# A change to a kernel

A Trainium2 kernel in Tile. Each change is traced through the code before it is run; then its result is given, and at the end why.

## The inputs

From the reference program:

~~~python
D_MODEL = 1024
BATCH = 1
SEQ = 512
DEPTH = 4
DEC_BATCH = 8
DEC_SEQ = 1
PAST_LEN = 1024
PAGE_SIZE = 128
N_MIXERS = 4
N_REPEAT = DEPTH // N_MIXERS
P_DIM = 256
EPS = 1e-6
A_HEADS = 8
A_DK = 128
A_DV = 256
A_WIDTH = A_HEADS * A_DV
A_CHUNK = 128
A_IN = 2 * A_HEADS * A_DK + 3 * A_WIDTH + 2 * A_HEADS
F_BIAS = 3.0
B_WIDTH = 2 * D_MODEL
CONV_W = 3
C_HEADS = 8
C_DH = 128
C_WIDTH = C_HEADS * C_DH
C_GROUPS = ((128, 1), (512, 4), (2048, 16))
C_BLOCK = 128
ROPE_DIM = C_DH // 4
ROPE_THETA = 500000.0
C_IN = 3 * len(C_GROUPS) * C_WIDTH + C_WIDTH
D_WIDTH = 2 * D_MODEL
D_WINDOWS = (2, 4, 8, 16)
D_GROUP = D_WIDTH // len(D_WINDOWS)
POOL_STATE = max(D_WINDOWS) - 1
kernel_name = 'hybrid_mlstm_conv_dilated_pool_step'
ATTN_KEYS = tuple(kv + '_w' + str(win) for win, _ in C_GROUPS for kv in ('k', 'v'))
STATE_KEYS = ('mlstm_C', 'mlstm_n', 'mlstm_m', 'conv') + ATTN_KEYS + ('pool',)
~~~

The reference program's inputs, by name, type and shape:

~~~text
x_prompt: float32 [1, 512, 1024]
x_sample: float32 [8, 1, 1024]
state_mlstm_C: float32 [1, 8, 8, 256, 128]
state_mlstm_n: float32 [1, 8, 8, 128]
state_mlstm_m: float32 [1, 8, 8]
state_conv: float32 [1, 8, 2, 2048]
cache_k_w128: float32 [1, 8, 128, 8, 128]
cache_v_w128: float32 [1, 8, 128, 8, 128]
cache_k_w512: float32 [1, 8, 512, 8, 128]
cache_v_w512: float32 [1, 8, 512, 8, 128]
cache_k_w2048: float32 [1, 8, 1024, 8, 128]
cache_v_w2048: float32 [1, 8, 1024, 8, 128]
state_pool: float32 [1, 8, 15, 2048]
p_prompt: float32 [4, 1, 512, 256]
p_sample: float32 [4, 8, 1, 256]
norm_g: float32 [4, 1024]
pe_w: float32 [4, 256, 1024]
pg_w: float32 [4, 1024, 1024]
final_g: float32 [1024]
a_w_in: float32 [1, 1024, 8208]
a_b_if: float32 [1, 16]
a_norm_g: float32 [1, 2048]
a_w_out: float32 [1, 2048, 1024]
b_w_in: float32 [1, 1024, 8192]
b_conv_w: float32 [1, 3, 2048]
b_w_out: float32 [1, 2048, 1024]
c_w_in: float32 [1, 1024, 10240]
c_w_out: float32 [1, 1024, 1024]
d_w_in: float32 [1, 1024, 4096]
d_w_grp: float32 [1, 4, 512, 512]
d_scale: float32 [1, 2048]
d_w_out: float32 [1, 2048, 1024]
~~~

## The kernel

This version passes the check below. Parts that the changes do not touch are left out, as marked.

~~~python
from contextlib import ExitStack
import numpy as np
import concourse.bass as bass
import concourse.tile as tile
from concourse import mybir
F32 = mybir.dt.float32
F32R = mybir.dt.float32r
AF = mybir.ActivationFunctionType
ALU = mybir.AluOpType
AX = mybir.AxisListType
P = 128
NP = 512
NS = 8
T = NP + NS
PARTS = (slice(0, 256), slice(256, T))
BASE = 256
PITCH = T
KD = 8
H = 8
EPS = 1e-6
SCALE = 128.0 ** -0.5
NEG = -1e30
BIG = 1e30
DILS = (1, 4, 16)
NROWS = (128, 128, 64)
# ... lines 26 to 61 stand in the diff
    def step(self):
        while self.gens:
            try:
                next(self.gens[0])
                return
            except StopIteration:
                self.gens.pop(0)
    def tick(self):
        self.credit += self.rate
        while self.credit >= 1:
            self.credit -= 1
            self.step()
    def drain(self):
        while self.gens:
            self.step()
class Gate(Stream):
    def __init__(self, rate):
        super().__init__(rate)
        self.run = []
    def step(self):
        if self.gens:
            self.run.append(self.gens.pop(0))
        for g in list(self.run):
            if next(g, self) is self:
                self.run.remove(g)
class Net:
    def __init__(self, ctx, tc, d):
        self.tc, self.nc, self.d = tc, tc.nc, d
        nc = self.nc
# ... lines 91 to 97 stand in the diff
        self.pa = pool("pa", bufs=4, space=bass.MemoryType.PSUM)
# ... lines 99 to 107 stand in the diff
        self.ident = self.cp.tile([P, P], F32, name="ident")
        self.ones = self.cp.tile([P, P], F32, name="ones")
        nc.vector.memset(self.eps, EPS)
        nc.vector.memset(self.onesd, 1.0 / 1024)
        nc.vector.memset(self.ones, 1.0)
        self.x = [self.xp.tile([P, T], F32, name=f"x{k}") for k in range(KD)]
    def nm(self, s):
        self.n += 1
        return f"{s}_{self.n}"
    def act(self, dt=F32, s="a", pool=None):
        return (pool or self.ap).tile([P, PITCH], dt, tag="a", name=self.nm(s))[:, :T]
    def psum(self):
        return self.pm.tile([P, 1024], F32, tag="mm", name=self.nm("ps"))
    def aux(self):
# ... lines 122 to 152 stand in the diff
    def mm6(self, ps, w, c, a, start, stop, m=P):
        mm = self.nc.tensor.matmul
        wh, wl = w[0][:, c : c + m], w[1][:, c : c + m]
        out = [self.part(ps, j, m) for j in range(2)]
        for j in range(2):
            mm(out[j], wh, a[0][:, PARTS[j]], start=start, stop=False)
        for j in range(2):
# ... lines 160 to 165 stand in the diff
        if isinstance(ps, tuple):
            return ps[j][:m, :n]
        return ps[:m, BASE + PARTS[j].start : BASE + PARTS[j].stop]
    def proj(self, name, *idx, a):
        ps = self.psum()
        n = len(a)
        if a is self.h:
            self.raw, a = self.hraw, list(a)
        for c in range(0, n, 8):
            w = self.weights(name, *idx, *([c // 8] if n > 8 else []))
            for k in range(8):
                self.mm6(ps, w, k * P, a[c + k], c + k == 0, c + k == n - 1)
                if k % 2:
                    self.tick()
        return ps[:, BASE : BASE + T]
    def proj_pair(self, name, a, n):
        ps = self.psum(), self.psum()
        for c in range(0, n, 8):
            w = []
# ... lines 185 to 191 stand in the diff
                        if k % 2:
# ... lines 193 to 199 stand in the diff
    def dot(self, out, a, b, junk):
        self.nc.vector.tensor_tensor_reduce(junk, a, b, 1.0, 0.0, ALU.mult, ALU.add, out)
    def split(self, t, scale=None, pools=(None, None)):
        nc = self.nc
        hi, lo = self.act(F32R, "hi", pools[0]), self.act(F32R, "lo", pools[1])
        if scale is None:
            nc.scalar.activation(hi, t, AF.Copy)
            nc.vector.tensor_sub(lo, t, hi.bitcast(F32))
        else:
            nc.scalar.activation(hi, t, AF.Copy, scale=scale)
            nc.vector.scalar_tensor_tensor(lo, t, scale, hi.bitcast(F32), ALU.mult, ALU.subtract)
        return hi, lo
    def scaled(self, ps, dst=None, scale=1.0, func=AF.Copy):
        nc = self.nc
        dst = self.act() if dst is None else dst
        if not self.raw:
            nc.scalar.activation(dst[:, :T], ps, func, scale=scale)
            return dst
        if self.late is not None:
            nc.scalar.activation(dst[:, :T], ps, AF.Copy, scale=scale)
            self.late.append(lambda: nc.vector.tensor_mul(dst[:, :T], dst[:, :T], self.r))
        elif scale == 1.0:
            nc.vector.tensor_mul(dst[:, :T], ps, self.r)
        else:
            nc.vector.scalar_tensor_tensor(dst[:, :T], ps, scale, self.r, ALU.mult, ALU.mult)
        if func != AF.Copy:
            nc.scalar.activation(dst[:, :T], dst[:, :T], func)
        return dst
    def ready(self, ps):
        return self.scaled(ps) if self.raw else ps
    def square_in(self, j):
        nc = self.nc
        if j == 0:
            self.acc = self.act()
            nc.scalar.activation(self.acc, self.x[0], AF.Square)
        else:
# ... lines 236 to 242 stand in the diff
        acc, r = self.acc, self.r
        def work():
            for _ in range(wait):
                yield
            for j in range(2):
                ps, cols = self.aux(), PARTS[j]
                n = cols.stop - cols.start
                nc.tensor.matmul(ps[:, :n], self.onesd, acc[:, cols], start=True, stop=True)
                nc.scalar.activation(r[:, cols], ps[:, :n], AF.Sqrt, bias=self.eps)
            for cols in PARTS:
                nc.vector.reciprocal(r[:, cols], r[:, cols])
            for rest in self.late:
                rest()
            self.late = None
            if not pace:
# ... lines 258 to 263 stand in the diff
                    yield
                t, hi = self.act(), self.act(F32R, "hi")
                nc.vector.scalar_tensor_tensor(t, self.x[k], self.col(g0 + k), r, ALU.mult, ALU.mult)
                nc.scalar.activation(hi, t, AF.Copy)
                yield
                lo = self.act(F32R, "lo")
                nc.vector.tensor_sub(lo, t, hi.bitcast(F32))
                new.append((hi, lo))
            for _ in range(4):
                yield
            hs[:] = new
            self.hraw = False
# ... lines 276 to 281 stand in the diff
        first = begun or self.proj_pair(name, y, 8 if i == 2 else 16)
        self.pt = [self.act() for _ in range(2)]
        for k in range(2):
            nc.sync.dma_start(self.pt[k], self.d["pT"][i, k])
        for j in range(KD):
            if j in (3, 4):
                self.pt[j - 3] = self.split(self.pt[j - 3])
            if j == 0:
                *_, pair = first
# ... lines 291 to 296 stand in the diff
        hs, we = [], None
        g0 = C_NG + (i + 1) * KD
        for j in range(KD):
            if j % 4 == 0:
                we = self.weights("w_pe", i, j // 4)
            pe = self.aux(), self.aux()
            for k in range(2):
                self.mm6(pe, we, ((j % 4) * 2 + k) * P, self.pt[k], k == 0, k == 1)
            if i == 3 and j == KD - 1:
                return self.final(xs, pe, hs)
            pg = self.proj("w_pg", i, j, a=xs)
            sg = self.act()
            nc.scalar.activation(sg, pg, AF.Sigmoid)
            for u in range(2):
                nc.vector.tensor_mul(sg[:, PARTS[u]], self.part(pe, u), sg[:, PARTS[u]])
            nc.vector.tensor_add(self.x[j], self.x[j], sg)
            if i < 3:
                hs.append(self.split(self.x[j], self.col(g0 + j)))
            else:
# ... lines 316 to 322 stand in the diff
        mm = nc.tensor.matmul
        j, n = KD - 1, T // 5
        w = self.weights("w_pg", 3, j)
        pg = self.psum(), self.psum()
        ms = self.aux()
        x, sg, sq = self.x[j], self.act(), self.act()
        xg.append(self.act())
        ch = lambda t, c: t[:, c * n : (c + 1) * n]
        for u in range(2):
            half, out = PARTS[u], pg[u][:, : PARTS[u].stop - PARTS[u].start]
            for k in range(KD):
                if u and k == 4:
                    for c in range(5):
                        mm(ms[:n, c : c + 1], ch(self.acc, c), self.onesd[:, 0:1], start=c == 0, stop=False)
                wh, wl = (t[:, k * P : (k + 1) * P] for t in w)
                for m, (a, b) in enumerate(((wh, 0), (wh, 1), (wl, 0))):
                    mm(out, a, xs[k][b][:, half], start=k + m == 0, stop=k == j and m == 2)
            nc.scalar.activation(sg[:, half], out, AF.Sigmoid)
            nc.vector.tensor_mul(sg[:, half], self.part(pe, u), sg[:, half])
# ... lines 342 to 345 left out
            nc.scalar.activation(xg[j][:, half], x[:, half], AF.Copy, scale=self.col(C_FG + j))
        rt = self.act()[:n, :5]
        with ExitStack() as st:
            fp = st.enter_context(self.tc.tile_pool(name="fin", bufs=1))
# ... lines 350 to 356 left out
            for c in range(5):
                mm(ms[:n, c : c + 1], ch(sq, c), self.onesd[:, 0:1], start=False, stop=c == 4)
# ... lines 359 to 361 left out
            for f in range(2):
                for c in range(5):
                    t, r = turned[c] if f == 0 else turn(1, c, self.aux()), rt[:, c : c + 1]
                    if (c + f) % 2:
                        nc.scalar.activation(y[f][:, c], t[:n], AF.Copy, scale=r)
                    else:
                        nc.vector.tensor_scalar_mul(y[f][:, c], t[:n], r)
                    if c in (1, 4):
                        cs, cols = slice(0, 2) if c == 1 else slice(2, 5), slice(f * 512, (f + 1) * 512)
                        nc.sync.dma_start(oy[:, cs, cols], y[f][:, cs])
    def mlstm(self, h, lay):
        nc, d, tc = self.nc, self.d, self.tc
        main, samp = Stream(1), Stream(1)
        self.streams = [self.norm, main, samp]
        with ExitStack() as st:
            mp = st.enter_context(tc.tile_pool(name="ml", bufs=1))
            m2 = st.enter_context(tc.tile_pool(name="ml2", bufs=2))
            big = mp.tile([P, P], F32, name="mbig")
            bif = mp.tile([H, 2], F32, name="bif")
            ms = mp.tile([H, NS], F32, name="ms")
            gh, gl = self.gw
            gps = self.psum()
            qps = self.psum()
            w0 = self.weights("w_a", 0)
            for k in range(KD + 4):
                if k >= 4:
                    self.mm6(qps, w0, (k - 4) * P, h[k - 4], k == 4, k == KD + 3)
                if k < KD:
                    self.mm6(gps, (gh, gl), k * 64, h[k], k == 0, k == KD - 1, m=64)
            gu = self.act()
            nc.scalar.activation(gu[:64], gps[:64, BASE : BASE + T], AF.Copy)
# ... lines 393 to 396 left out
            scr_s = self.dr.tile([3, H, NS], F32, name="scr_s")
            scr_g = self.dr.tile([2, H, NP], F32, name="scr_g")
            scr_kq = self.dr.tile([H, 2, NS, P], F32, name="scr_kq")
            sgb = mp.tile([P, 3, H, NS], F32, name="sgb")
# ... lines 401 to 403 left out
            nin = mp.tile([P, H, NS], F32, name="nin")
            nc.sync.dma_start(nin, d["n_in"])
            S = dict(
                vt=vt, nin=nin, big=big, gc=gc, scr_g=scr_g, sgb=sgb, scr_kq=scr_kq, m2=m2, hs=[],
                ksa=mp.tile([P, H, NS], F32, name="ks_all"), qsa=mp.tile([P, H, NS], F32, name="qs_all"),
                vsa=mp.tile([P, H, 2, NS], F32, name="vs_all"), osa=mp.tile([P, 2, H, NS], F32, name="os_all"),
                numa=mp.tile([P, 2, H, NS], F32, name="num_all"), nfin=mp.tile([P, H], F32, name="nfin"),
            )
            main.gens.append(self.mlstm_gates(gu, bif, ms, scr_s, scr_g, sgb, gc, mp))
            for hd in range(H):
# ... lines 414 to 421 left out
                so = []
# ... lines 423 to 431 left out
        ex = lay.enter_context(tc.tile_pool(name="mly", bufs=16))
# ... lines 433 to 440 left out
    def gated(self, y, z, o, done, pools=(None, None)):
        def work():
            nc = self.nc
            if not done:
                nc.scalar.activation(z, z, AF.Silu)
                yield
            nc.vector.tensor_mul(z, o, z)
            yield
            hi, lo = self.act(F32R, "hi", pools[0]), self.act(F32R, "lo", pools[1])
            nc.scalar.activation(hi, z, AF.Copy)
            yield
            nc.vector.tensor_sub(lo, z, hi.bitcast(F32))
            y.append((hi, lo))
        self.gate.gens.append(work())
    def mlstm_gates(self, gu, bif, ms, scr_s, scr_g, sgb, gc, mp):
        nc, d = self.nc, self.d
        for _ in range(7):
# ... lines 458 to 509 left out
        for _ in range(8):
# ... lines 511 to 521 left out
    def mlstm_head(self, hd, q, k, v, so, rows, S):
        nc, d, m2 = self.nc, self.d, S["m2"]
        mm = nc.tensor.matmul
# ... lines 525 to 531 left out
        sp = self.aux()
# ... lines 533 to 554 left out
        PT, kw = self.act(), self.act()
        nc.vector.tensor_mul(PT[:, :NP], sp, E[:, :NP])
        nc.vector.tensor_mul(c4(kw), c4(kp), c4(E)[:, :, P - 1 : P].broadcast_to([P, 4, P]))
        for _ in range(4):
# ... lines 559 to 597 left out
        nc.vector.tensor_mul(num[:, :, :256], num[:, :, :256], ri.unsqueeze(2).broadcast_to([P, 4, 256]))
        for _ in range(4):
            yield
        for u in range(2):
# ... lines 602 to 604 left out
            nc.vector.scalar_tensor_tensor(
                so[u][:, :NP], hp, self.col(C_AG + 2 * hd + u), so[u][:, :NP], ALU.mult, ALU.mult)
            S["hs"].append(so[u])
        yield
    def mlstm_state(self, hd, S):
        nc, d, m2, sgb = self.nc, self.d, S["m2"], S["sgb"]
        Cs = []
        for u in range(2):
            Cs.append(m2.tile([P, NS, P], F32, tag="Ci", name=self.nm("Ci"), bufs=4))
# ... lines 614 to 623 left out
        kqb = m2.tile([P, 2, NS, P], F32, tag="kqb", name=self.nm("kqb"), bufs=1)
# ... lines 625 to 628 left out
        for _ in range(2 if hd else 4):
            yield
        for u in range(2):
            for b in range(NS):
                nc.scalar.activation(Cs[u][:, b], Cs[u][:, b], AF.Copy, scale=sgb[:, 0, hd, b : b + 1])
                if b % 4 == 3:
                    yield
            for b in range(NS):
                nc.vector.scalar_tensor_tensor(
                    Cs[u][:, b], kqb[:, 0, b], wv[:, u, b : b + 1], Cs[u][:, b], ALU.mult, ALU.add)
# ... lines 639 to 641 left out
            tmp = m2.tile([P, P], F32, tag="ctmp", name=self.nm("ctmp"), bufs=1)
# ... lines 643 to 646 left out
    def mlstm_sample(self, S, mp):
# ... lines 648 to 651 left out
        wk = mp.tile([P, H, NS], F32, name="wk")
# ... lines 653 to 657 left out
        for _ in range(4):
# ... lines 659 to 663 left out
        nc.vector.scalar_tensor_tensor(den, dps[:, :64], -1.0, f64(sgb[:, 2]), ALU.mult, ALU.max)
# ... lines 665 to 667 left out
        nc.vector.tensor_mul(nf, nf, den.unsqueeze(1).broadcast_to([P, 2, 64]))
# ... lines 669 to 671 left out
        for _ in range(4):
            yield
        mps = self.aux()
        nc.tensor.matmul(mps[:, :64], self.ones, sq[:, 0], start=True, stop=True)
        nc.scalar.activation(den, mps[:, :64], AF.Sqrt, bias=self.eps, scale=1.0 / 256)
        yield
        nc.vector.reciprocal(den, den)
        nc.vector.tensor_mul(nf, nf, den.unsqueeze(1).broadcast_to([P, 2, 64]))
        nc.vector.tensor_mul(nf, nf, S["osa"].rearrange("p v h b -> p v (h b)"))
        for j in range(16):
            nc.gpsimd.tensor_scalar_mul(S["hs"][j][:, NP:T], S["numa"][:, j % 2, j // 2], self.col(C_AG + j))
# ... lines 683 to 698 stand in the diff
                if self.late is None:
                    nc.vector.tensor_mul(cx, self.ready(ps), xb)
# ... lines 701 to 720 stand in the diff
    def attention(self, h, lay):
        nc, d, tc = self.nc, self.d, self.tc
        rope, main, samp = Stream(1), Stream(1), Stream(1.15)
        self.streams = [self.norm, rope, main, samp, self.gate]
        o, self.o_done = [], []
        with ExitStack() as st:
            mp = lay.enter_context(tc.tile_pool(name="at", bufs=1))
            m2 = lay.enter_context(tc.tile_pool(name="at2", bufs=2))
            cs = [self.act()[:32] for _ in range(2)]
            for i in range(2):
                nc.sync.dma_start(cs[i], d["rope"][:, i])
            mask = mp.tile([P, 512], F32, name="mask")
            nc.sync.dma_start(mask, d["mask"])
            for hd in range(H):
                q, k, v = [], [], []
                for g in range(3):
                    keep = 0 if g else NP - P
                    q.append(self.scaled(self.proj("w_c", 24 * g + hd, a=h)))
                    rope.gens.append(self.rope(q[g], cs))
                    k.append(self.scaled(self.proj("w_c", 24 * g + 8 + hd, a=h)))
                    rope.gens.append(self.rope(k[g], cs, d[f"o_k{g}"][hd], keep))
                    v.append(self.scaled(self.proj("w_c", 24 * g + 16 + hd, a=h)))
                    nc.sync.dma_start(d[f"o_v{g}"][hd], v[g][:, keep:T])
                rope.drain()
                o.append(self.act())
                main.gens.append(self.attn_head(q, k, v, o[hd], m2, mask))
                samp.gens.append(self.attn_sample(hd, q, k, v, o[hd], m2))
            y, zs = [], []
            sent = []
            def gate():
                while len(sent) < min(len(zs), len(self.o_done)):
                    n = len(sent)
                    sent.append(n)
                    self.gated(y, zs[n], o[n], False)
            for j in range(H):
                zs.append(self.scaled(self.proj("w_c", 72 + j, a=h)))
                if j > 1:
                    gate()
        def finish():
            main.drain()
            samp.drain()
            gate()
        self.finish = finish
        return y
    def rope(self, t, cs, out=None, keep=0):
# ... lines 766 to 768 left out
        nc.gpsimd.tensor_mul(b[:32], t[:32], cs[0])
        nc.gpsimd.tensor_mul(a[:32], a[:32], cs[1])
        for _ in range(3):
            yield
        nc.vector.tensor_add(t[:32], a[:32], b[:32])
        if out is not None:
            nc.sync.dma_start(out, t[:, keep:T])
    def attn_head(self, q, k, v, o, m2, mask):
        nc = self.nc
        mm = nc.tensor.matmul
        ch = lambda t, c: t[:, c * P : (c + 1) * P]
        rs = lambda t, r: t[:, r:NP:4]
        S = m2.tile([P, 15, P], F32, tag="S", name=self.nm("S"), bufs=1)
        st = m2.tile([P, 12, 2], F32, tag="st", name=self.nm("st"))
        mx, l = st[:, :, 0], st[:, :, 1]
        nmx = m2.tile([P, 12], F32, tag="nmx", name=self.nm("nmx"))
        b3 = lambda t, n: t.unsqueeze(1).broadcast_to([P, n, t.shape[-1]])
        S1 = S[:, 1:7].rearrange("p (t u) c -> p t (u c)", u=2)
        def exps(i0, n):
            nc.vector.tensor_scalar_mul(mx[:, i0 : i0 + n], mx[:, i0 : i0 + n], SCALE)
            nc.vector.tensor_scalar_mul(nmx[:, i0 : i0 + n], mx[:, i0 : i0 + n], -1.0)
            for i in range(i0, i0 + n):
                blk = S[:, 0] if i == 0 else S1[:, i - 1] if i < 4 else S[:, 3 + i]
                nc.scalar.activation(blk, blk, AF.Exp, bias=nmx[:, i : i + 1], scale=SCALE, accum_out=l[:, i : i + 1])
        s1a = self.aux()
        mm(s1a[:, :P], ch(q[0], 0), ch(k[0], 0), start=True, stop=True)
        mm(s1a[:, P : 3 * P], ch(q[0], 1), k[0][:, 0 : 2 * P], start=True, stop=True)
# ... lines 796 to 799 left out
        for c in (2, 3):
            mm(s1b[:, (c - 2) * 256 : (c - 1) * 256], ch(q[0], c), k[0][:, (c - 1) * P : (c + 1) * P], start=True, stop=True)
# ... lines 802 to 807 left out
        nc.sync.dma_start(bounce.rearrange("(n p) a -> p n a", p=P), st[:, 0:4])
        nc.sync.dma_start(st[:, 0:4], bounce.rearrange("(p r) a -> p r a", r=4))
        for g in (1, 2):
            sp = self.aux()
# ... lines 812 to 848 left out
        for _ in range(6):
# ... lines 850 to 867 left out
        for _ in range(4):
# ... lines 869 to 879 left out
        for n, i in enumerate(order):
            g, c, cols = uses[i]
# ... lines 882 to 886 left out
    def attn_sample(self, hd, q, k, v, o, m2):
        nc, d = self.nc, self.d
        mm = nc.tensor.matmul
# ... lines 890 to 897 left out
    def attn_sample_steps(self, hd, qs, qk, vn, o, m2):
        nc, d = self.nc, self.d
        mm = nc.tensor.matmul
        off = (0, 128, 256)
        wait = lambda n: range(n)
# ... lines 903 to 928 left out
        yield from wait(2)
# ... lines 930 to 936 left out
        yield from wait(6)
# ... lines 938 to 941 left out
        yield from wait(3)
        yield from sum_k(2)
        load_v(1)
        sp = self.aux()
        for g in range(3):
            mm(sp[:NS, 320 + g : 321 + g], qk[:, g], self.ones[:, 0:1], start=True, stop=True)
        yield from wait(5)
# ... lines 949 to 957 left out
        yield from wait(1)
# ... lines 959 to 965 left out
        yield from wait(8)
# ... lines 967 to 970 left out
        yield from wait(2)
# ... lines 972 to 975 left out
    def pooling(self, h, lay):
# ... lines 977 to 979 left out
        with ExitStack() as st:
            mp = st.enter_context(tc.tile_pool(name="po", bufs=1))
            m2 = st.enter_context(tc.tile_pool(name="po2", bufs=2))
            rp = st.enter_context(tc.tile_pool(name="por", bufs=12))
            sp = mp.tile([P, 16, 16, NS], F32, name="pool_s")
# ... lines 985 to 988 left out
            first = self.proj_pair("w_do", y, 16)
            last = None
            for g in range(4):
# ... lines 992 to 1000 left out
                last = rr, zs
# ... lines 1002 to 1006 left out
    def grouped(self, g, rr, zs, y):
        for i, z in enumerate(zs):
# ... lines 1009 to 1011 left out
            ps = self.psum() if wide else (self.aux(), self.aux())
# ... lines 1013 to 1019 left out
    def window(self, g, j, h, m2, sp, pp, ic):
# ... lines 1021 to 1027 left out
        cur, lo, sh = xp, 0, 1
# ... lines 1029 to 1034 left out
        stt = nc.vector.scalar_tensor_tensor
# ... lines 1036 to 1042 left out
    def run(self):
# ... lines 1044 to 1058 left out
        for j in range(KD):
            h.append(self.split(self.x[j], self.col(C_NG + j)))
            if j == 0:
                for q in range(2):
                    src = gw.rearrange("p (k m) -> p k m", k=8)[:, :, q * H : (q + 1) * H]
                    hi, lo = (t.rearrange("p (k m) -> p k m", k=8)[:, :, 32 * q : 32 * q + H] for t in (gh, gl))
# ... lines 1065 to 1076 left out
        ):
            with ExitStack() as lay:
                y, first = mixer(h, lay), None
                if i == 3:
                    y, first = y
                xs = self.out_proj(w, y, i, first)
            h = self.embed(i, xs)
OUTS = {
    "o_y": [T, 1024],
    "o_C_p": [H, P, 256], "o_C_s": [H, P, 2, NS, P],
    "o_n_p": [P, H], "o_n_s": [P, H, NS],
    "o_m_p": [H, 1], "o_m_s": [H, NS],
    "o_conv_p": [P, 16, 2], "o_conv_s": [P, 16, 2, NS],
    "o_k0": [H, P, P + NS], "o_v0": [H, P, P + NS],
    "o_k1": [H, P, T], "o_v1": [H, P, T],
    "o_k2": [H, P, T], "o_v2": [H, P, T],
    "o_pool_p": [P, 16, 15], "o_pool_s": [P, 16, 15, NS],
}
def constants():
# ... lines 1096 to 1100 left out
    c, s = np.cos(ang), np.sin(ang)
# ... lines 1102 to 1112 left out
    invcnt = np.broadcast_to(cnt.astype(f)[None], (P, 4, 16))
    return {"rope": rope, "mask": mask, "mbig": mbig, "invcnt": np.ascontiguousarray(invcnt), "ident": np.eye(P, dtype=f)}
def layout(a):
# ... lines 1116 to 1126 left out
    cols = [fcol(a["norm_g"]), fcol(a["final_g"]), fcol(a["a_norm_g"]), fcol(a["b_conv_w"]), fcol(a["d_scale"])]
    out = {
        "xT": c(x.reshape(T, KD, P).transpose(2, 1, 0)),
        "pT": c(p.reshape(4, T, 2, P).transpose(0, 2, 3, 1)),
        "cols": c(np.concatenate(cols, axis=1)),
        "w_a": tiles(wa[:, :8192]),
# ... lines 1133 to 1135 left out
        "w_b": tiles(a["b_w_in"][0]),
        "w_bo": tiles16(a["b_w_out"][0]),
        "w_c": tiles(a["c_w_in"][0]),
        "w_co": tiles(a["c_w_out"][0]),
        "w_d": tiles(a["d_w_in"][0]),
        "w_do": tiles16(a["d_w_out"][0]),
        "w_grp": c(a["d_w_grp"][0].reshape(4, 4, P, 2, 2, P).transpose(0, 3, 2, 4, 1, 5).reshape(4, 2, P, 1024)),
        "w_pg": c(a["pg_w"].reshape(4, 8, P, 8, P).transpose(0, 3, 2, 1, 4).reshape(4, 8, P, 1024)),
        "w_pe": c(a["pe_w"].reshape(4, 2, P, 2, 4, P).transpose(0, 3, 2, 4, 1, 5).reshape(4, 2, P, 1024)),
        "C_in": c(a["state_mlstm_C"][0].reshape(NS, H, 2, P, P).transpose(1, 3, 2, 0, 4)),
# ... lines 1146 to 1150 left out
    for g, (n, s) in enumerate((("w128", 1), ("w512", 4), ("w2048", 16))):
# ... lines 1152 to 1154 left out
def program(nc, arrays):
    d = {}
    for name, a in arrays.items():
        d[name] = nc.dram_tensor(name, a.shape, F32, kind="ExternalInput").ap()
    for name, s in OUTS.items():
        d[name] = nc.dram_tensor(name, s, F32, kind="ExternalOutput").ap()
    with tile.TileContext(nc) as tc, ExitStack() as ctx:
        Net(ctx, tc, d).run()
def kernel(**inputs):
    import concourse.bacc as bacc
# ... lines 1165 to 1171 stand in the diff
    y = r["o_y"]
    outs = [
        c(y[:NP].reshape(1, NP, 1024)), c(y[NP:].reshape(NS, 1, 1024)),
        c(r["o_C_p"].transpose(0, 2, 1)[None, None]),
        c(r["o_C_s"].transpose(3, 0, 2, 1, 4).reshape(1, NS, H, 256, P)),
        c(r["o_n_p"].T[None, None]), c(r["o_n_s"].transpose(2, 1, 0)[None]),
        c(r["o_m_p"].reshape(1, 1, H)), c(r["o_m_s"].T[None]),
        c(r["o_conv_p"].transpose(2, 1, 0).reshape(1, 1, 2, 2048)),
        c(r["o_conv_s"].transpose(3, 2, 1, 0).reshape(1, NS, 2, 2048)),
    ]
    for g in range(3):
        for s in "kv":
            t = r[f"o_{s}{g}"].transpose(2, 0, 1)
            n = t.shape[0] - NS
            outs += [c(t[:n].reshape(1, 1, n, H, P)), c(t[n:].reshape(1, NS, 1, H, P))]
# ... lines 1187 to 1191 left out
~~~

## The check

Each version is built for the chip and then run in the instruction-level simulator with its race detector on. The run must end, and the outputs must be finite and agree with the reference within bounds. A version can fail by a data race, a semaphore race, a deadlock, NaN or inf, wrong values, a read of memory that it has not written, or a refusal by the build. The simulator fills memory that was never written with NaN and refuses most reads of bytes that still belong to an earlier tile. Tile gives a tile its slot at its first write; tiles of one tag take their slots in the order in which the code first writes them, while other ready work may be reordered; a deadlock over slots is found when the kernel is built.

## Change 1, to the kernel above

~~~diff
--- before.py
+++ after.py
@@ -26,36 +26,95 @@
 POOLED = ((0, 0), (1, 0), (0, 1), (1, 1), (0, 2), (1, 2), (0, 3), (1, 3))
 C_NG, C_FG, C_AG, C_CW, C_DS = 0, 32, 40, 56, 104
 NCOL = 120
+NPLAIN = 2
+HALF = T // 2
+FBUFS, HBUFS, SBUFS = 4, 4, 4
+class Item:
+    def __init__(self, *keys, cost=5.76, life=None):
+        self.keys, self.cost, self.life = keys, cost, life
 def plan():
     out = []
+    add = lambda *key, **kw: out.append(Item(key, **kw))
     def end(i, name, halves, begun=False):
         cs = range(2 if halves else 1)
-        out.extend((name, j, c) if halves else (name, j) for c in cs for j in range(2) if c or not begun)
-        out.extend((name, j, c) if halves else (name, j) for j in range(2, KD) for c in cs)
+        for c in cs:
+            for j in range(2):
+                if c or not begun:
+                    last = c == len(cs) - 1 or i == 1
+                    add(name, j, *([c] if halves else []), life=(2 - j) * 5.76 if last else None)
+        for j in range(2, KD):
+            for c in cs:
+                add(name, j, *([c] if halves else []))
         for j in range(KD):
             if j % 4 == 0:
-                out.append(("w_pe", i, j // 4))
-            out.append(("w_pg", i, j))
+                add("w_pe", i, j // 4, cost=0, life=28.8)
+            add("w_pg", i, j, cost=7.2)
     for hd in range(H):
-        out.extend(("w_a", j) for j in (hd, 8 + hd, 16 + 2 * hd, 17 + 2 * hd, 32 + 2 * hd, 33 + 2 * hd))
-    out.extend(("w_a", 48 + j) for j in range(16))
+        for j in (hd, 8 + hd, 16 + 2 * hd, 17 + 2 * hd, 32 + 2 * hd, 33 + 2 * hd):
+            add("w_a", j)
+    for j in range(16):
+        add("w_a", 48 + j)
     end(0, "w_ao", True)
     for j in range(16):
-        out.extend(("w_b", 16 * q + j) for q in (2, 1, 0, 3))
+        if j < NPLAIN:
+            for q in (2, 1, 0, 3):
+                add("w_b", 16 * q + j)
+        else:
+            for q in ((2, 1), (0, 3)):
+                out.append(Item(*(("w_b", 16 * u + j) for u in q), cost=10.08))
     end(1, "w_bo", True)
     for hd in range(H):
-        out.extend(("w_c", 8 * q + hd) for q in range(9))
-    out.extend(("w_c", 72 + j) for j in range(H))
+        for q in range(9):
+            add("w_c", 8 * q + hd)
+    for j in range(H):
+        add("w_c", 72 + j)
     end(2, "w_co", False)
     for g in range(4):
         for n, (u, i) in enumerate(POOLED):
             if g and n == 2:
-                out.extend(("w_grp", g - 1, i) for i in range(2))
-            out.append(("w_d", 16 * u + 4 * g + i))
-    out.extend(("w_do", j, 0) for j in range(2))
-    out.extend(("w_grp", 3, i) for i in range(2))
+                for m in range(2):
+                    add("w_grp", g - 1, m)
+            add("w_d", 16 * u + 4 * g + i)
+    for j in range(2):
+        add("w_do", j, 0)
+    for m in range(2):
+        add("w_grp", 3, m)
     end(3, "w_do", True, True)
     return out
+def due(items):
+    ops, t, seq = [], 0.0, 0
+    slots = {"wf": [0.0] * FBUFS, "wh": [0.0] * HBUFS, "hs": [0.0] * SBUFS}
+    def take(tag, until):
+        free = slots[tag]
+        at = min(free)
+        free.remove(at)
+        free.append(until)
+        return at
+    def at(time, i, op):
+        nonlocal seq
+        ops.append((time, seq, i, op))
+        seq += 1
+        return time
+    for i, it in enumerate(items):
+        it.begin = t
+        if len(it.keys) == 1:
+            ld = min(slots["wf"])
+            sp = at(max(ld, take("wh", t + (it.life or it.cost))), i, "split")
+            at(take("wf", sp) - 0.01, i, "load")
+        else:
+            ld, ld2 = sorted(slots["wf"])[:2]
+            one = at(max(ld, ld2, t - 14.1), i, "sum")
+            h1 = at(max(ld, take("wh", t + 5.76), t - 14.4), i, "high")
+            h2 = at(max(ld2, take("wh", t + 10.08), one + 4), i, "high2")
+            low1 = at(max(h1 + 1.3, one + 3), i, "low")
+            low2 = at(max(h2 + 1.3, one + 3), i, "low2")
+            at(take("wf", max(low1, one + 5.8)) - 0.01, i, "load")
+            at(take("wf", low2) - 0.01, i, "load2")
+            for n, need, until in (("2", t - 7.2, t + 2.88), ("1", t - 5.7, t + 8.64), ("4", t - 1.4, t + 14.4)):
+                h = at(max(take("hs", until), need, one + 3), i, "high" + "s" + n)
+                at(h + 0.6, i, "lows" + n)
+        t += it.cost
+    return sorted(ops)
 class Stream:
     def __init__(self, rate):
         self.rate, self.credit, self.gens = rate, 0.0, []
@@ -91,7 +150,7 @@
         ctx.enter_context(tc.manual_schedule())
         pool = lambda name, **kw: ctx.enter_context(tc.tile_pool(name=name, **kw))
         self.cp = pool("const", bufs=1)
-        self.wp = pool("w", bufs=3)
+        self.wp = pool("w", bufs=HBUFS)
         self.xp = pool("xres", bufs=1)
         self.ap = pool("act", bufs=49)
         self.pm = pool("pm", bufs=2, space=bass.MemoryType.PSUM)
@@ -99,9 +158,10 @@
         self.dr = pool("scr", bufs=1, space=bass.MemoryType.DRAM)
         self.n = 0
         self.streams = []
-        self.gate, self.finish = Gate(0.5), None
-        self.wkeys, self.wf, self.wc = plan(), {}, {}
-        self.wpos = self.ndma = self.ncast = 0
+        self.gate, self.finish, self.look = Gate(0.5), None, 0
+        self.items = plan()
+        self.ops, self.begun, self.made = due(self.items), 0, set()
+        self.wt, self.wpos, self.clock, self.pend = {}, 0, 0.0, None
         self.cols = self.cp.tile([P, NCOL], F32, name="cols")
         self.eps = self.cp.tile([P, 1], F32, name="eps")
         self.onesd = self.cp.tile([P, P], F32, name="onesd")
@@ -122,31 +182,71 @@
         return self.pa.tile([P, 512], F32, tag="ax", name=self.nm("ax"))
     def col(self, i):
         return self.cols[:, i : i + 1]
+    def make(self, i, op):
+        if (i, op) in self.made:
+            return
+        self.made.add((i, op))
+        nc, it = self.nc, self.items[i]
+        t = self.wt.setdefault(i, {})
+        f = lambda tile: tile.bitcast(F32)
+        new = lambda tag, n=1024, pool=None, dt=F32R: (pool or self.wp).tile([P, n], dt, tag=tag, name=self.nm(tag))
+        def high(k, tag, n=1024, pool=None):
+            t["h" + k] = new(tag, n, pool)
+            nc.scalar.activation(t["h" + k], t["w" + k], AF.Copy)
+        def low(k, tag, n=1024, pool=None):
+            t["l" + k] = new(tag, n, pool)
+            nc.vector.tensor_sub(t["l" + k], t["w" + k], f(t["h" + k]))
+        a, b = slice(0, 512), slice(512, 1024)
+        sub = nc.gpsimd.tensor_sub
+        if op in ("load", "load2"):
+            n = 2 if op == "load2" else 1
+            key = it.keys[n - 1]
+            t[f"w{n}"] = self.wp.tile([P, 1024], F32, tag="wf", name=self.nm("wf"), bufs=FBUFS)
+            nc.sync.dma_start(t[f"w{n}"], self.d[key[0]][key[1:]])
+        elif op == "split":
+            high("1", "wh")
+            low("1", "wl")
+        elif op == "sum":
+            w1, w2 = t["w1"], t["w2"]
+            s1, s2, s4 = (self.act()[:, :512] for _ in range(3))
+            nc.gpsimd.tensor_add(s1, w2[:, a], w2[:, b])
+            sub(w2[:, a], w1[:, a], w2[:, a])
+            sub(s2, s1, w1[:, a])
+            sub(s4, w1[:, b], s2)
+            t.update(ws1=s1, ws2=s2, ws4=s4)
+        else:
+            k = op.removeprefix("high").removeprefix("low") or "1"
+            step = high if op.startswith("high") else low
+            if k[0] == "s":
+                step(k, op[0] + "s", 512, self.sp)
+            else:
+                step(k, "w" + op[0])
+    def pump(self, step=0.0):
+        nxt = self.items[min(self.wpos, len(self.items) - 1)].begin
+        self.clock = max(self.clock, min(self.clock + step, nxt))
+        while self.begun < len(self.ops) and self.ops[self.begun][0] <= self.clock + 0.01:
+            self.make(*self.ops[self.begun][2:])
+            self.begun += 1
     def fetch(self, upto):
-        while self.ndma < min(upto, len(self.wkeys)):
-            key = self.wkeys[self.ndma]
-            wf = self.wp.tile([P, 1024], F32, tag="wf", name=self.nm("wf"))
-            self.nc.sync.dma_start(wf, self.d[key[0]][key[1:]])
-            self.wf[self.ndma] = wf
-            self.ndma += 1
+        for i in range(upto):
+            self.make(i, "load")
     def cast(self, upto):
-        nc = self.nc
-        while self.ncast < min(upto, len(self.wkeys)):
-            self.fetch(self.ncast + 1)
-            wf = self.wf.pop(self.ncast)
-            wh = self.wp.tile([P, 1024], F32R, tag="wh", name=self.nm("wh"), bufs=4)
-            nc.scalar.activation(wh, wf, AF.Copy)
-            wl = self.wp.tile([P, 1024], F32R, tag="wl", name=self.nm("wl"), bufs=4)
-            nc.vector.tensor_sub(wl, wf, wh.bitcast(F32))
-            self.wc[self.ncast] = (wh, wl)
-            self.ncast += 1
-    def weights(self, *key, ahead=4):
+        for i in range(upto):
+            self.make(i, "load")
+            self.make(i, "split")
+    def item(self, *keys):
         i = self.wpos
-        assert self.wkeys[i] == key, (self.wkeys[i], key)
+        assert self.items[i].keys == keys, (self.items[i].keys, keys)
         self.wpos += 1
-        self.cast(i + ahead)
-        self.fetch(i + 2 + ahead)
-        return self.wc.pop(i)
+        self.clock = self.items[i].begin
+        self.pump()
+        while any((j, op) not in self.made for _, _, j, op in self.ops[self.begun :] if j == i):
+            self.make(*self.ops[self.begun][2:])
+            self.begun += 1
+        return self.wt.pop(i)
+    def weights(self, *key):
+        t = self.item(key)
+        return t["h1"], t["l1"]
     def tick(self):
         for s in self.streams:
             s.tick()
@@ -160,6 +260,51 @@
             mm(out[j], wh, a[1][:, PARTS[j]], start=False, stop=False)
         for j in range(2):
             mm(out[j], wl, a[0][:, PARTS[j]], start=False, stop=stop)
+        self.pump(0.72)
+    def seven(self, keys, B, dst, done):
+        nc = self.nc
+        mm = nc.tensor.matmul
+        t = self.item(*keys)
+        a, b = slice(0, 512), slice(512, 1024)
+        u, v = self.psum(), self.psum()
+        r1, r6 = u[:, :HALF], u[:, 512 : 512 + HALF]
+        r4, r5 = v[:, :HALF], v[:, 512 : 512 + HALF]
+        part = lambda n, cols=slice(0, 512): (t["h" + n][:, cols], t["l" + n][:, cols])
+        halves = self.act(), self.act()
+        s1, u2, u3 = halves[0][:, :HALF], halves[0][:, HALF:], halves[1][:, :HALF]
+        add = nc.vector.tensor_add
+        def product(out, w, name, start):
+            for k in range(4):
+                c = slice(k * P, (k + 1) * P)
+                hi, lo = B[name][k]
+                go = {} if start else {"skip_group_check": True}
+                mm(out, w[0][:, c], hi, start=start and k == 0, stop=False, **go)
+                mm(out, w[0][:, c], lo, start=False, stop=False, **go)
+                mm(out, w[1][:, c], hi, start=False, stop=k == 3, **go)
+            self.pump(1.44)
+            self.tick()
+        def last():
+            product(r5, part("s4"), "22", False)
+            add(dst[0][:, HALF:], r5, u2)
+            done()
+        product(r1, part("1", a), "11", True)
+        nc.scalar.activation(s1, r1, AF.Copy)
+        product(r6, part("s2"), "T2", True)
+        add(u2, r6, s1)
+        self.flush()
+        product(r1, part("1", b), "21", False)
+        nc.scalar.activation(dst[0][:, :HALF], r1, AF.Copy)
+        product(r6, part("2", a), "T3", False)
+        add(u3, r6, s1)
+        product(r5, part("s1"), "T1", True)
+        product(r4, part("2", b), "T4", True)
+        pair = lambda x, n: x.rearrange("p (u c) -> p u c", u=2)[:, :, :n]
+        add(pair(dst[1], HALF), pair(v, HALF), u3.unsqueeze(1).broadcast_to([P, 2, HALF]))
+        self.pend = last
+    def flush(self):
+        if self.pend:
+            last, self.pend = self.pend, None
+            last()
     @staticmethod
     def part(ps, j, m=P):
         n = PARTS[j].stop - PARTS[j].start
@@ -185,7 +330,15 @@
             for lo, hi in ((0, 7), (7, 8)) if c + 8 == n else ((0, 8),):
                 for j in range(2):
                     if not lo:
-                        w.append(self.weights(name, j, *([c // 8] if n > 8 else []), ahead=4 - j))
+                        w.append(self.weights(name, j, *([c // 8] if n > 8 else [])))
+                    if c == 0 and self.look:
+                        if j:
+                            for k in range(8):
+                                self.need(a, k)
+                                for m in range(2):
+                                    self.mm6(ps[m], w[m], k * P, a[k], k == 0, False)
+                                self.tick()
+                        continue
                     for k in range(lo, hi):
                         self.need(a, c + k)
                         self.mm6(ps[j], w[j], k * P, a[c + k], c + k == 0, c + k == n - 1)
@@ -193,7 +346,7 @@
                             self.tick()
             yield [t[:, BASE : BASE + T] for t in ps]
     def need(self, a, i):
-        while len(a) <= i:
+        while len(a) <= min(i + self.look, 15):
             if not (self.gate.gens or self.gate.run):
                 self.finish()
             self.gate.step()
@@ -236,7 +389,7 @@
             sq = self.act()
             nc.scalar.activation(sq, self.x[j], AF.Square)
             nc.vector.tensor_add(self.acc, self.acc, sq)
-    def finish_norm(self, hs, g0, wait, idle, pace):
+    def finish_norm(self, hs, g0, wait, idle, pace, sums=None):
         nc = self.nc
         self.r = self.act()
         self.late, self.raw, self.hraw = [], True, True
@@ -258,6 +411,9 @@
                 return
             for _ in range(idle):
                 yield
+            if sums is not None:
+                yield from self.summed(g0, r, sums)
+                return
             new = []
             for k in range(KD):
                 for _ in range(pace):
@@ -276,6 +432,41 @@
         self.h = hs
         self.norm = Stream(1)
         self.norm.gens.append(work())
+    def summed(self, g0, r, B):
+        nc = self.nc
+        B.update({n: [] for n in ("11", "21", "22", "T1", "T2", "T3", "T4")})
+        a, b = slice(0, HALF), slice(HALF, T)
+        f = lambda t: t.bitcast(F32)
+        sub = nc.gpsimd.tensor_sub
+        for k in range(4):
+            t, u = self.act(), self.act()
+            for dst, j in ((t, k), (u, k + 4)):
+                nc.vector.scalar_tensor_tensor(dst, self.x[j], self.col(g0 + j), r, ALU.mult, ALU.mult)
+            yield
+            ta, tb = self.act(), self.act()
+            sub(ta[:, a], t[:, b], t[:, a])
+            sub(tb[:, a], u[:, b], t[:, b])
+            sub(ta[:, b], u[:, b], ta[:, a])
+            sub(tb[:, b], u[:, a], ta[:, b])
+            b1, hi, lo = self.act(F32R, "b1"), self.act(F32R, "hi"), self.act(F32R, "lo")
+            nc.scalar.activation(b1[:, a], t[:, a], AF.Copy)
+            nc.scalar.activation(hi, u, AF.Copy)
+            nc.vector.tensor_sub(b1[:, b], t[:, a], f(b1)[:, a])
+            yield
+            yield
+            hs = self.act(F32R, "ha", self.ex), self.act(F32R, "hb", self.ex)
+            ls = self.act(F32R, "la", self.ex), self.act(F32R, "lb", self.ex)
+            for h, s in zip(hs, (ta, tb)):
+                nc.scalar.activation(h, s, AF.Copy)
+            nc.vector.tensor_sub(lo, u, f(hi))
+            yield
+            for h, l, s in zip(hs, ls, (ta, tb)):
+                nc.vector.tensor_sub(l, s, f(h))
+            ta, tb = ls
+            B["11"].append((b1[:, a], b1[:, b]))
+            for n, h, l, c in (("21", hi, lo, a), ("22", hi, lo, b), ("T1", hs[0], ta, a), ("T2", hs[0], ta, b),
+                               ("T3", hs[1], tb, a), ("T4", hs[1], tb, b)):
+                B[n].append((h[:, c], l[:, c]))
     def out_proj(self, name, y, i, begun=None):
         nc = self.nc
         xs = []
@@ -291,6 +482,7 @@
             ps = pair[j] if j < 2 else self.proj(name, j, a=y)
             nc.vector.tensor_add(self.x[j], ps, self.x[j])
             xs.append(self.split(self.x[j]))
+        self.look = 0
         return xs
     def embed(self, i, xs):
         nc, d = self.nc, self.d
@@ -316,7 +508,8 @@
                 hs.append(self.act())
                 nc.scalar.activation(hs[j], self.x[j], AF.Copy, scale=self.col(C_FG + j))
             self.square_in(j)
-        self.finish_norm(hs, g0, 3, *((4, 4), (2, 3), (0, 0))[i])
+        self.sums = {} if i == 0 else None
+        self.finish_norm(hs, g0, 3, *((2, 1), (2, 3), (0, 0))[i], sums=self.sums)
         return hs
     def final(self, xs, pe, xg):
         nc, d = self.nc, self.d
@@ -683,16 +876,34 @@
     def conv(self, h, lay):
         nc, d, tc = self.nc, self.d, self.tc
         self.streams = [self.norm, self.gate]
-        y = []
-        ex = lay.enter_context(tc.tile_pool(name="cvy", bufs=16))
+        y, yf = [], []
+        ex = self.ex = lay.enter_context(tc.tile_pool(name="cvy", bufs=16))
         with ExitStack() as st:
             mp = st.enter_context(tc.tile_pool(name="cv", bufs=1))
+            self.sp = st.enter_context(tc.tile_pool(name="ws", bufs=SBUFS))
             sin = mp.tile([P, 16, 2, NS], F32, name="cv_in")
             nc.sync.dma_start(sin, d["conv_in"])
             so = mp.tile([P, 16, 2, NS], F32, name="cv_s")
             po = mp.tile([P, 16, 2], F32, name="cv_p")
             nc.gpsimd.tensor_copy(so[:, :, 0], sin[:, :, 1])
-            for j in range(16):
+            def taps(j, cx):
+                nc.gpsimd.tensor_copy(po[:, j], cx[:, NP - 2 : NP])
+                nc.gpsimd.tensor_copy(so[:, j, 1], cx[:, NP:T])
+                w0, w1, w2 = (self.col(C_CW + 16 * t + j) for t in range(3))
+                yc = self.act()
+                nc.scalar.activation(yc, cx, AF.Copy, scale=w2)
+                return yc, w0, w1
+            def conv(j, cx, yc, w0, w1):
+                stt = nc.vector.scalar_tensor_tensor
+                stt(yc[:, 1:NP], cx[:, 0 : NP - 1], w1, yc[:, 1:NP], ALU.mult, ALU.add)
+                stt(yc[:, 2:NP], cx[:, 0 : NP - 2], w0, yc[:, 2:NP], ALU.mult, ALU.add)
+                stt(yc[:, NP:T], sin[:, j, 1], w1, yc[:, NP:T], ALU.mult, ALU.add)
+                stt(yc[:, NP:T], sin[:, j, 0], w0, yc[:, NP:T], ALU.mult, ALU.add)
+            def times(yc, z):
+                yield
+                nc.vector.tensor_mul(z, yc, z)
+                yf.append(z)
+            for j in range(NPLAIN):
                 xb = self.scaled(self.proj("w_b", 32 + j, a=h))
                 ps = self.proj("w_b", 16 + j, a=h)
                 cx = self.act()
@@ -701,20 +912,42 @@
                 else:
                     self.scaled(ps, cx)
                     self.late.append(lambda: nc.vector.tensor_mul(cx, cx, xb))
-                nc.gpsimd.tensor_copy(po[:, j], cx[:, NP - 2 : NP])
-                nc.gpsimd.tensor_copy(so[:, j, 1], cx[:, NP:T])
-                w0, w1, w2 = (self.col(C_CW + 16 * t + j) for t in range(3))
-                yc = self.act()
-                nc.scalar.activation(yc, cx, AF.Copy, scale=w2)
+                c = taps(j, cx)
                 ps = self.proj("w_b", j, a=h)
-                stt = nc.vector.scalar_tensor_tensor
-                stt(yc[:, 1:NP], cx[:, 0 : NP - 1], w1, yc[:, 1:NP], ALU.mult, ALU.add)
-                stt(yc[:, 2:NP], cx[:, 0 : NP - 2], w0, yc[:, 2:NP], ALU.mult, ALU.add)
-                stt(yc[:, NP:T], sin[:, j, 1], w1, yc[:, NP:T], ALU.mult, ALU.add)
-                stt(yc[:, NP:T], sin[:, j, 0], w0, yc[:, NP:T], ALU.mult, ALU.add)
-                nc.vector.tensor_mul(yc, self.ready(ps), yc)
+                conv(j, cx, *c)
+                nc.vector.tensor_mul(c[0], self.ready(ps), c[0])
                 z = self.scaled(self.proj("w_b", 48 + j, a=h), func=AF.Silu)
-                self.gated(y, z, yc, True, pools=(None, ex))
+                self.gate.gens.append(times(c[0], z))
+            self.norm.drain()
+            h.clear()
+            def block(j):
+                xb, cx, bg, z = (self.act() for _ in range(4))
+                c = []
+                def first():
+                    nc.vector.tensor_mul(cx, cx, xb)
+                    c.extend(taps(j, cx))
+                    conv(j, cx, *c)
+                def second():
+                    nc.scalar.activation(z, z, AF.Silu)
+                    nc.vector.tensor_mul(c[0], bg, c[0])
+                    self.gate.gens.append(times(c[0], z))
+                self.seven((("w_b", 32 + j), ("w_b", 16 + j)), self.sums, (xb, cx), first)
+                self.seven((("w_b", j), ("w_b", 48 + j)), self.sums, (bg, z), second)
+            for j in range(NPLAIN, 16):
+                block(j)
+            def parts(n):
+                hi = self.act(F32R, "hi", ex if n > 3 else None)
+                nc.scalar.activation(hi, yf[n], AF.Copy)
+                yield
+                lo = self.act(F32R, "lo")
+                nc.vector.tensor_sub(lo, yf[n], hi.bitcast(F32))
+                y.append((hi, lo))
+            self.flush()
+            self.gate.drain()
+            while self.gate.run:
+                self.gate.step()
+            self.gate.gens.extend(parts(n) for n in range(16))
+            self.look = 4
             nc.sync.dma_start(d["o_conv_p"], po)
             nc.sync.dma_start(d["o_conv_s"], so)
         return y
@@ -1165,7 +1398,7 @@
     from concourse.bass_utils import run_bass_kernel_spmd
     arrays = layout({k: np.asarray(v) for k, v in inputs.items()})
     arrays.update(constants())
-    nc = bacc.Bacc("TRN2", target_bir_lowering=False, num_devices=1)
+    nc = bacc.Bacc("TRN2", target_bir_lowering=False, num_devices=1, dynamic_dma_scratch_size=1024)
     program(nc, arrays)
     r = run_bass_kernel_spmd(nc, [arrays], core_ids=[0]).results[0]
     c = np.ascontiguousarray
~~~

### Trace

1. The diff in order:
 - `plan()` now returns `Item`s with cost and life. `due()` turns them into timed ops over simulated slots `wf`, `wh`, `hs` (4 each).
 - Pool `w` gets `bufs=4`, and `wf`, by its own `bufs=FBUFS`, goes from 3 to 4 slots of 4096 B; `wh` and `wl` stay at 4.
 - `make`, `pump`, `item` and `weights` replace the old fetch and cast loop; `mm6` ends in `pump(0.72)`.
 - `seven` and `flush` are new: seven half products, over both `pm` slots.
 - `proj_pair` and `need` gain `look`; `finish_norm` and `summed` build operand sums; `conv` has 2 plain columns, then 14 blocks; pool `ws` has tags `hs`, `ls`.
 - `dynamic_dma_scratch_size=1024`.

2. Keys. `add("w_a", j)` gives `keys == (("w_a", j),)`, and `weights(*key)` calls `self.item(key)`, the same tuple. Pairs: `((2, 1), (0, 3))` with j=2 gives (34,18) and (2,50). `block(2)` asks for `32 + j, 16 + j`, then `j, 48 + j`. Equal. For `w_bo` the order is (0,0),(1,0),(0,1),(1,1), which is what `proj_pair` asks for.

3. Names. `"highs2"` reduces to `"s2"`, reads `t["ws2"]` and writes `t["hs2"]`. `"lows2"` writes `t["ls2"]`. `"high"` reduces to `"1"`. `part("s2")` and `part("1", a)` find these keys. `self.sp` exists before the first `highs2`: that op lies no earlier than t-7.2, while 8 plain items (46.08) stand between conv's start and t.

4. Algebra. Let A11=w1a, A12=w1b, A21=w2a, A22=w2b. The code forms s1=A21+A22, then w2a becomes A11-A21, s2=s1-A11 and s4=A12-s2. `high2` is timed at `one + 4` or later, so it sees the changed w2. `summed` gives T1=B12-B11, T3=B22-B12, T2=B22-T1, and `tb[:, b]`=B21-T2, which is minus Winograd's T4.
 - r1 = A11·B11, copied to s1, then += A12·B21: C11.
 - u2 = P6+P1. r6 += S3·T3, so u3 = P1+P6+P7.
 - v = (A22·(B21-T2), S1·T1), and v+u3 gives C21 and C22.
 - `last`: r5 += S4·B22, plus u2: C12.
 All four quadrants are right. `b1[:, b]` is the low part of t's first half, and B["11"] pairs it so.

5. PSUM. `u[:, :HALF]` and `u[:, 512:...]` are different banks, 260 fp32 each. Each bank gets one `start=True`, and later products add where the bits are set. The Trainium skill's PSUM page says the first matmul clears its bank only, and that a synchronised read in the middle of a group is allowed. So s1's copy of r1 before the second product keeps the sum valid. `tensor_add` has one PSUM input each time; the two-bank read of v is one operand.

6. `pm` has 2 slots. Does the next `seven` ask for v' before the pending r5 is read? u' is first written by its first product, and the previous u was last read by `add(u3, r6, s1)`. `self.flush()` stands before `product(r5, ...)`, the first write of v'. The final `flush()` precedes `proj_pair`. Closed.

7. Slot times for pairs. Products advance 1.44 each: w1's last use ends at t+5.76, s2's at t+2.88, s1's at t+8.64, w2's at t+10.08, s4's at the next item's +4.32, i.e. t+14.4. These equal the `until` values. Next pair, T=t+10.08: `wh` is free at t-4.32 (T-14.4) and at t. `hs` frees at t+2.88, t+4.32, t+8.64 against needs t+2.88, t+4.38, t+8.68. No forced op. At the pair-to-`w_bo` change the free times t-4.32, t, t+5.76, t+10.08 all come before the begins.

8. `take("wf", sp)` returns a free time and `- 0.01` puts the next load just before the split that frees the slot. At the start, loads 0 to 7 all carry -0.01 and splits 0 to 3 carry 0, with 4 slots. Is that a cycle? Load 4 on the sync queue waits for split 0, which needs load 0 and a free `wh`. Load 8 (5.75) waits for split 4 (5.76), which needs item 0's matmuls; those depend on nothing behind load 8. Release rests on accessors, and ready work on other engines may go on. No cycle in the dependencies; how strictly `manual_schedule` treats this order is not printed.

9. The first loop of `mlstm` calls `mm6` 16 times against item 0's 5.76. After 8 calls the clock is at its cap and split 4 is emitted while w0 is still to be used for k=6..11. ScalarE then waits for PE. PE's remaining matmuls read `h`, split beforehand in `run`, and `gps`/`qps`, already held. That ends too; the wait is only early.

10. Embed: per j, 10 `mm6` make 7.2, the cost of `w_pg`. `w_pe` lives 28.8, four of these. Fits.

11. Activation slots (49). Plain phase: h 16, B 12, temporaries about 4, r 1, column tiles about 5, weight sums 3 to 6: about 44 as an upper count. Late blocks: yf 15, B 12, halves 4, block tiles about 7, sums 6: 44. Out projection: hi 4 + lo 16 + xs 16 + pt 4 = 40. `ex` holds exactly 4·4=16, later 12 `hi` parts after the T operands' last product. Fits.

12. SBUF in conv, bytes: w 49152, x 16640, act 101920, cvy 33280, cv 2176, ws 16384, visible constants about 2052: 221604. The limit with 1024 scratch is about 228,200, so about 6,600 remain. Even with gate weights of 2048+2048+512 outside `act` it is 226212. The mixers not changed gain 4096 and get 15360 back. No printed DMA is issued from GpSimd.

13. Norm state. `summed` returns without `hraw = False`. The plain columns use raw h with r, so `scaled` still multiplies by r. `late` is None after the fourth tick, as `wait` is 3 still, before the first `scaled`. `norm.drain()` stands before the first `seven`, so all B lists hold 4 entries. `self.ex` is set at conv's start, before the ticks that reach `summed`.

14. Gate. `times` yields once, then multiplies and appends in order. After `flush`, `gate.drain()` and the `run` loop, yf has 16 entries. `parts` appends 16; `need` caps at 15, so `finish()` is not reached. With `look`, j=0 continues and j=1 runs both outputs, all of c=0 with stop False. The c=8 half closes. `life` for i==1 covers both weights. `look` is reset to 0 in `out_proj`.

15. Ordering of in-place work: `sum` on GpSimd reads w1 and writes w2, and these and the accesses of `high`/`low` are tracked tile accesses, with waits generated. GpSimd touches SBUF only.

16. No fault was found. The riskiest new access is the deferred r5 product with the reuse of v's slot, closed by `self.flush()` before the first write of v'. What is left is the early emission of loads and of split 4, which could be refused as a slot deadlock only if the builder took the written order strictly. The forecast is a pass.

Verdict before the run: it passes the check (chance of passing: 77 in 100).

### Result

The version passed the check. It also gave the right result on a Trainium2 chip.

## Why change 1 passed

A near version deadlocked:

~~~text
DeadlockException: Deadlock detected!
Tile ps_48_334 (needed by I-335, InstMatmult from kernel.py::264) is waiting for a slot of tag 'mm' of pool 'pm' (bufs=2); all of that tag's slots are held by ps_35_191, ps_36_192.
Tile w_45_309 (needed by I-310, InstDMACopy from kernel.py::206) is waiting for a slot of tag 'w' of pool 'w' (bufs=6); all of that tag's slots are held by w_38_196, w_40_201, w_41_203, w_43_256, w_6_112, w_7_114.
Tile wh_44_306 (needed by I-307, InstActivation from kernel.py::197) is waiting for a slot of tag 'wh' of pool 'w' (bufs=4); all of that tag's slots are held by wh_29_166, wh_37_193, wh_39_198, wh_42_253.
[cut]
~~~

From that version to this one (the hunks that bear on the fault; 11 others are left out):

~~~diff
--- before.py
+++ after.py
@@ -99,20 +99,19 @@
         it.begin = t
         if len(it.keys) == 1:
-            end = t + (it.life or it.cost)
-            ld = at(take("w", end), i, "load")
-            at(max(ld, take("wh", end)), i, "split")
+            ld = min(slots["wf"])
+            sp = at(max(ld, take("wh", t + (it.life or it.cost))), i, "split")
+            at(take("wf", sp) - 0.01, i, "load")
         else:
-            ld = at(take("w", t + 5.76), i, "load")
-            ld2 = at(take("w", t + 10.08), i, "load2")
-            one = at(max(ld + 1, ld2 + 3, take("sum", t + 8.64)), i, "sum")
-            four = at(max(one + 4.2, take("sum4", t + 14.4)), i, "sum4")
-            h1 = at(max(ld + 3, take("wh", t + 5.76)), i, "high")
-            h2 = at(max(one + 3, take("wh", t + 10.08)), i, "high2")
-            hs = at(max(one + 4.4, h2), i, "highs")
-            h4 = at(max(four + 1.6, hs), i, "high4")
-            at(h2 + 1.3, i, "low2")
-            at(max(hs, h2 + 1.3) + 1.2, i, "lows")
-            at(max(four + 1.6, h1 + 1.3), i, "low")
-            at(h4 + 0.7, i, "low4")
+            ld, ld2 = sorted(slots["wf"])[:2]
+            one = at(max(ld, ld2, t - 14.1), i, "sum")
+            h1 = at(max(ld, take("wh", t + 5.76), t - 14.4), i, "high")
+            h2 = at(max(ld2, take("wh", t + 10.08), one + 4), i, "high2")
+            low1 = at(max(h1 + 1.3, one + 3), i, "low")
+            low2 = at(max(h2 + 1.3, one + 3), i, "low2")
+            at(take("wf", max(low1, one + 5.8)) - 0.01, i, "load")
+            at(take("wf", low2) - 0.01, i, "load2")
+            for n, need, until in (("2", t - 7.2, t + 2.88), ("1", t - 5.7, t + 8.64), ("4", t - 1.4, t + 14.4)):
+                h = at(max(take("hs", until), need, one + 3), i, "high" + "s" + n)
+                at(h + 0.6, i, "lows" + n)
         t += it.cost
     return sorted(ops)
@@ -203,32 +202,27 @@
             n = 2 if op == "load2" else 1
             key = it.keys[n - 1]
-            t[f"w{n}"] = new("w")
-            nc.sync.dma_start(f(t[f"w{n}"]), self.d[key[0]][key[1:]])
+            t[f"w{n}"] = self.wp.tile([P, 1024], F32, tag="wf", name=self.nm("wf"), bufs=FBUFS)
+            nc.sync.dma_start(t[f"w{n}"], self.d[key[0]][key[1:]])
         elif op == "split":
-            high("h1", "w1", "wh")
-            low("w1", "h1")
+            high("1", "wh")
+            low("1", "wl")
         elif op == "sum":
-            w1, w2 = f(t["w1"]), f(t["w2"])
-            t["s"] = new("s", pool=self.sp)
-            sm = f(t["s"])
-            nc.gpsimd.tensor_add(sm[:, a], w2[:, a], w2[:, b])
+            w1, w2 = t["w1"], t["w2"]
+            s1, s2, s4 = (self.act()[:, :512] for _ in range(3))
+            nc.gpsimd.tensor_add(s1, w2[:, a], w2[:, b])
             sub(w2[:, a], w1[:, a], w2[:, a])
-            sub(sm[:, b], sm[:, a], w1[:, a])
-        elif op == "sum4":
-            t["s4"] = new("s4", 512, self.sp)
-            sub(f(t["s4"]), f(t["w1"])[:, b], f(t["s"])[:, b])
-        elif op == "high":
-            high("h1", "w1", "wh")
-        elif op == "high2":
-            high("h2", "w2", "wh")
-        elif op == "highs":
-            high("hs", "s", "hs", pool=self.sp)
-        elif op == "high4":
-            high("h4", "s4", "h4", 512, self.sp)
+            sub(s2, s1, w1[:, a])
+            sub(s4, w1[:, b], s2)
+            t.update(ws1=s1, ws2=s2, ws4=s4)
         else:
-            k = op[3:] or "1"
-            low("s" if k == "s" else "s4" if op == "low4" else "w" + k, "h" + k)
+            k = op.removeprefix("high").removeprefix("low") or "1"
+            step = high if op.startswith("high") else low
+            if k[0] == "s":
+                step(k, op[0] + "s", 512, self.sp)
+            else:
+                step(k, "w" + op[0])
     def pump(self, step=0.0):
-        self.clock += step
+        nxt = self.items[min(self.wpos, len(self.items) - 1)].begin
+        self.clock = max(self.clock, min(self.clock + step, nxt))
         while self.begun < len(self.ops) and self.ops[self.begun][0] <= self.clock + 0.01:
             self.make(*self.ops[self.begun][2:])
~~~

The change emits weight splits from a simulated clock. It could most easily break if a split is written before the matmuls that free its `wh` slot and those matmuls in turn need work queued behind the split.

In the near version, `pump` ran `self.clock += step` without a bound. The first loop of `mlstm` calls `mm6` 16 times with only item 0 taken, so 16 × 0.72 = 11.52. By `due`, that is when item 5's split takes item 1's `wh` slot. Item 1's matmuls come after the loop, in a new `psum()` tile.

The message fits this cycle. `wh_44_306` (likely item 5's split) waits behind four held `wh` slots. `ps_48_334` waits for `ps_35_191` or `ps_36_192` (likely `gps` and `qps`). The ScalarE copy `nc.scalar.activation(gu[:64], ...)` that reads `gps` is written after that split. `manual_schedule` likely keeps ScalarE's instructions in the order written.

`self.clock = max(self.clock, min(self.clock + step, nxt))` keeps it right. With `wpos` at 1, `nxt` is 5.76. Item 4's split may be emitted, and it needs only item 0's matmuls, which have `gps` and `qps` already. Item 5's split waits until the clock reaches 11.52, which the bound allows only at the `pump` after item 1's last matmuls are written. The slot rule comes from the message and the bound from the code. The near version with only this line added was not run.

The trace in hindsight. Steps 8 and 9 decided it. Step 9 counts 16 calls against 5.76, stops the clock "at its cap" after 8, and shows that split 4 needs only matmuls that can run. It neither quotes the bounding line nor asks what 11.52 would release. Step 16 instead ranks the deferred r5 product and `flush()` as riskiest, so the main risk is closed only in part.

The result settles the doubt whether this order of loads and splits is refused as a slot deadlock: it is not. It also settles that the space fits. Steps 11 and 12 rested partly on left-out lines, and the hidden tiles remain uncounted.

To carry over. When a planned clock decides where prefetch instructions are written, check in the loop with the most clock steps per item that no split is emitted before matmuls that free its slot and that themselves need work queued behind the split, and find the line that bounds the clock.
